# A change to a kernel

A Trainium2 kernel in Tile. Each change is traced through the code before it is run; then its result is given, and at the end why.

## The inputs

From the reference program:

~~~python
D_MODEL = 1024
BATCH = 1
SEQ = 512
DEPTH = 1
DEC_BATCH = 8
DEC_SEQ = 1
PAST_LEN = 4096
PAGE_SIZE = 128
N_RET_HEADS = 4
RET_DK = 256
RET_DV = 512
RET_QK = N_RET_HEADS * RET_DK
RET_V = N_RET_HEADS * RET_DV
CHUNK = 128
ROPE_BASE = 10000.0
CONV_CH = D_MODEL
CONV_WIDTH = 31
CONV_STATE = CONV_WIDTH - 1
D_FF = -(-(8 * D_MODEL) // (3 * 256)) * 256
EPS = 1e-6
SPLITS = [RET_QK, RET_QK, RET_V, RET_V, CONV_CH, CONV_CH, D_MODEL, D_MODEL]
D_IN = sum(SPLITS)
SPLIT_IDX = [int(v) for v in np.cumsum(SPLITS)[:-1]]
kernel_name = "retention_conformer_parallel_decoder_step"
_first_inputs = setup_inputs
_narrow_inputs = setup_inputs
~~~

The reference program's inputs, by name, type and shape:

~~~text
x_prompt: float32 [1, 512, 1024]
x_sample: float32 [8, 1, 1024]
c_prompt: float32 [1, 1024]
c_sample: float32 [8, 1024]
state_ret: float32 [1, 8, 4, 256, 512]
state_conv: float32 [1, 8, 30, 1024]
w_in: float32 [1, 1024, 10240]
w_ada: float32 [1, 1024, 6144]
b_ada: float32 [1, 6144]
g_pre1: float32 [1, 1024]
g_post1: float32 [1, 1024]
g_pre2: float32 [1, 1024]
g_post2: float32 [1, 1024]
conv_w: float32 [1, 31, 1024]
conv_b: float32 [1, 1024]
conv_ln_g: float32 [1, 1024]
conv_ln_b: float32 [1, 1024]
w_conv_out: float32 [1, 1024, 1024]
ret_gn_g: float32 [1, 2048]
w_ret_out: float32 [1, 2048, 1024]
w_out: float32 [1, 1024, 1024]
w_ffn_gate: float32 [1, 1024, 2816]
w_ffn_up: float32 [1, 1024, 2816]
w_ffn_down: float32 [1, 2816, 1024]
~~~

## The kernel

This version passes the check below. Parts that the changes do not touch are left out, as marked.

~~~python
from collections import deque
import numpy as np
import concourse.bass as bass
import concourse.tile as tile
from concourse import mybir
F32 = mybir.dt.float32
F32R = mybir.dt.float32r
I32 = mybir.dt.int32
AF = mybir.ActivationFunctionType
ALU = mybir.AluOpType
AX = mybir.AxisListType
PSUM = bass.MemoryType.PSUM
DRAM = bass.MemoryType.DRAM
P = 128
D = 1024
KT = 8
L = 512
NB = 8
T = L + NB
HT = T // 2
NH = 4
DK = 256
DV = 512
CW = 31
CS = CW - 1
DFF = 2816
NF = DFF // P
PAST = 4096
EPS = 1e-6
MAGIC = float(0x5F3759DF)
T4_BUFS = 44
T2_BUFS = 7
DMA_AHEAD = 2
SPLIT_AHEAD = 8000.0
V_PRE1, V_POST1, V_PRE2, V_POST2, V_CB, V_LNG, V_LNB = (8 * i for i in range(7))
V_GN = 56
V_BADA = 72
V_CW = 120
V_GDEC = 368
V_COLS = 384
C_ONE = 128
C_SEL = 256
C_COLS = 265
def log_gamma():
    f = np.float32
    return np.log(f(1.0) - np.exp(np.linspace(np.log(f(1.0 / 32.0)), np.log(f(1.0 / 512.0)), NH, dtype=f)))
LOG_GAMMA = log_gamma()
GAMMA = [float(np.exp(np.float32(v))) for v in LOG_GAMMA]
class Item:
    after = None
    def __init__(self, pe, post=None, pieces=(), cost=0.0, pre=None):
        self.pe, self.post, self.pieces, self.cost, self.pre = pe, post, list(pieces), cost, pre
class Piece:
    def __init__(self, k, src, shape, split=True):
        self.k, self.src, self.shape, self.want_split = k, src, list(shape), split
        self.raw = self.hi = self.lo = None
    def load(self):
        self.raw = self.k.t4(self.shape)
        self.k.nc.sync.dma_start(self.raw, self.src)
    def split(self):
        if self.want_split:
            self.hi, self.lo = self.k.split(self.raw, self.shape, late=self.k.late_w)
            self.raw = None
class Ctx:
    def __init__(self, tc, pools):
        self.tc, self.nc = tc, tc.nc
        self.big, self.mid, self.small, self.acc, self.ps, self.dram = pools
        self.n = 0
        self.dve_t = 0.0
        self.pe_t = 0.0
        self.hq, self.lq = deque(), deque()
        self.late, self.late_w = [], []
    def _t(self, pool, shape, dt, tag):
        self.n += 1
        return pool.tile(list(shape), dt, tag=tag, name=f"{tag}_{self.n}")
    def t4(self, shape, dt=F32):
        return self._t(self.big, shape, dt, "T4")
    def t2(self, shape, dt=F32):
        return self._t(self.mid, shape, dt, "T2")
    def sm(self, shape, tag, dt=F32):
        return self._t(self.small, shape, dt, tag)
    def pacc(self):
        return self._t(self.acc, [P, 2, 512], F32, "acc")
    def pps(self):
        return self._t(self.ps, [P, 512], F32, "ps")
    def _n(self, ap):
        n = 1
        for s in ap.shape[1:]:
            n *= s
        return n
    def dve(self, ap, rate=0.96, extra=0.0):
        self.dve_t += self._n(ap) / rate + 75 + extra
    def tt(self, out, a, b, op):
        self.dve(out)
        self.nc.vector.tensor_tensor(out=out, in0=a, in1=b, op=op)
    def add(self, out, a, b):
        self.tt(out, a, b, ALU.add)
    def sub(self, out, a, b):
        self.tt(out, a, b, ALU.subtract)
    def mul(self, out, a, b):
        self.tt(out, a, b, ALU.mult)
    def stt(self, out, a, s, b, op0, op1):
        self.dve(out, extra=40)
        self.nc.vector.scalar_tensor_tensor(out=out, in0=a, scalar=s, in1=b, op0=op0, op1=op1)
    def ts(self, out, a, s1, s2, op0, op1=None):
        self.dve(out, rate=1.92, extra=60)
        if op1 is None:
            self.nc.vector.tensor_scalar(out, a, s1, None, op0=op0)
        else:
            self.nc.vector.tensor_scalar(out, a, s1, s2, op0=op0, op1=op1)
    def act(self, out, a, func, bias=None, scale=None):
        kw = {}
        if bias is not None:
            kw["bias"] = bias
        if scale is not None:
            kw["scale"] = scale
        self.nc.scalar.activation(out, a, func, **kw)
    def copy(self, out, a):
        self.nc.scalar.copy(out, a)
    def split(self, raw, shape, tiles=None, late=None):
        if tiles is None:
            tiles = (self.t4(shape, F32R), self.t4(shape, F32R))
        hi, lo = tiles
        self.copy(hi, raw)
        if late is None:
            late = self.late
        late.append(lambda: self.sub(lo, raw, hi.bitcast(F32)))
        return hi, lo
    def settle(self, q):
        while q:
            q.pop(0)()
    def rsqrt(self, m, alloc):
        i1 = alloc(I32)
        self.ts(i1, m.bitcast(I32), 1, None, ALU.logical_shift_right)
        y = alloc(F32)
        self.ts(y.bitcast(I32), i1, -1.0, MAGIC, ALU.mult, ALU.add)
        a = alloc(F32)
        for _ in range(3):
            self.mul(a, y, y)
            self.stt(a, a, -0.5, m, ALU.mult, ALU.mult)
            self.stt(y, a, 1.5, y, ALU.add, ALU.mult)
        return y
    def rsqrt_small(self, ps_ap, n, c):
        m = self.sm([P, 8], "rs_m")[:n, :c]
        self.ts(m, ps_ap, 1.0 / D, EPS, ALU.mult, ALU.add)
        cnt = [0]
        def al(dt):
            cnt[0] += 1
            return self.sm([P, 8], f"rs_{cnt[0]}", dt)[:n, :c]
        return self.rsqrt(m, al)
    def mm(self, out, w, x, start, stop):
        self.nc.tensor.matmul(out, lhsT=w, rhs=x, start=start, stop=stop)
    def task(self, q, cost, fn, tag=None):
        q.append((cost, fn, tag))
    def flush(self, q, tag):
        while any(t[2] == tag for t in q):
            q.popleft()[1]()
    def background(self):
        while True:
            q = self.hq if self.hq else self.lq
            if not q or self.dve_t + (0 if q is self.hq else q[0][0]) > self.pe_t:
                return
            q.popleft()[1]()
            self.settle(self.late)
    def run(self, items, dma_ahead, split_ahead):
        pieces, first = [], {}
        for i, it in enumerate(items):
            for p in it.pieces:
                if p not in first:
                    first[p] = len(pieces)
                    pieces.append(p)
        loaded = done = 0
        tops = [max([first[p] for p in it.pieces], default=-1) + 1 for it in items]
        top = 0
        for i, it in enumerate(items):
            top = max(top, tops[i])
            want = max(top, max(tops[i:i + 2]))
            t, j = 0.0, i + 1
            while j < len(items) and t < split_ahead:
                if tops[j]:
                    want = max(want, min(tops[j], top + 3))
                t += items[j].cost
                j += 1
            while loaded < min(len(pieces), want + dma_ahead):
                pieces[loaded].load()
                loaded += 1
            fresh = done < tops[i]
            while done < min(len(pieces), want):
                pieces[done].split()
                done += 1
# ... lines 191 to 203 left out
            self.dve_t = max(self.dve_t, self.pe_t - 2000.0)
            if self.late and not self.late_w and self.lq:
                self.lq.popleft()[1]()
            self.settle(self.late_w)
            self.settle(self.late)
def layer_body(tc, ins, outs):
    nc = tc.nc
    with tc.tile_pool(name="big", bufs=T4_BUFS) as big, tc.tile_pool(name="mid", bufs=T2_BUFS) as mid, \
            tc.tile_pool(name="small", bufs=1) as small, \
            tc.tile_pool(name="acc", bufs=2, space=PSUM) as acc, \
            tc.tile_pool(name="ps", bufs=4, space=PSUM) as ps, \
            tc.tile_pool(name="dram", bufs=1, space=DRAM) as dram, tc.manual_schedule():
        emit(Ctx(tc, (big, mid, small, acc, ps, dram)), ins, outs)
def halves(ap2d):
    return ap2d.rearrange("p (a b) -> p a b", a=2)
def emit(k, ins, outs):
# ... lines 220 to 231 left out
    X = []
# ... lines 233 to 237 left out
    def ada_src(blk, i):
        return ins["w_ada"][blk, i]
    def ada_finish(blk, src, ncol):
        def pe():
            t = k.pps()
            pe.t = t
            for m in range(4):
                nc.tensor.transpose(t[:, m * 32:m * 32 + ncol], src()[:ncol, m * P:(m + 1) * P], ident[:ncol, :ncol])
        def post():
            o = blk * 4
            v = pe.t.rearrange("p (a b) -> p a b", b=32)[:, 0:4, :]
            bias = vec[:, V_BADA + o:V_BADA + o + 4].unsqueeze(2).to_broadcast([P, 4, 9])
            if ncol == 18:
                r = k.sm([P, 4, 9], "ada_r")
                add(r, v[:, :, 9:18], bias)
                v, bias = r, v
                add(mod[:, o:o + 4, :], v, bias[:, :, 0:9])
            else:
                add(mod[:, o:o + 4, :], v[:, :, 0:9], bias)
        return Item(pe, post, cost=450)
    def ada_item(blk, native=False):
        pcs = [Piece(k, ada_src(blk, i), [P, 2, 512], split=not native) for i in range(4)]
        box = {}
        def post():
            e = k.t2([P, 512])
            n = 9 if native else 18
            k.copy(e[:n, :], box["ps"][:n, :])
            box["e"] = e
        def step(i):
            def pe():
                if i == 0:
                    box["ps"] = k.pps()
                t = box["ps"]
                pc = pcs[i]
                for c in range(2):
                    kt = 2 * i + c
                    if native:
                        k.mm(t[:9, :], cs32[:, kt, :], pc.raw[:, c, :], kt == 0, kt == KT - 1)
                    else:
                        k.mm(t[:18, :], cs[:, kt, :], pc.hi[:, c, :], kt == 0, False)
                        k.mm(t[:18, :], cs[:, kt, :], pc.lo[:, c, :], False, kt == KT - 1)
            return Item(pe, post if i == 3 else None, [pcs[i]], 1720 if native else 870)
        return [step(i) for i in range(4)] + [ada_finish(blk, lambda: box["e"], 9 if native else 18)]
    def fold(t, n, out=None):
        o = out if out is not None else k.t2([P, n])
        add(o, t[:, 0, :], t[:, 1, :])
        return o
    def chunks(n):
        return (104, [104 * i for i in range(5)]) if n == T else (87, [0, 87, 173])
    def token_sums(srcs, n, dst):
        def pe():
            t = k.pps()
            box[dst] = t
            w, starts = chunks(n)
            ss = srcs()
            for c, o in enumerate(starts):
                for i, q in enumerate(ss):
                    k.mm(t[:w, c:c + 1], q[:, o:o + w], ones[:, 0:1], i == 0, i == len(ss) - 1)
        return pe
    def token_rsqrt(n, src, dst, q, tag):
        w, starts = chunks(n)
        def f():
            box[dst] = k.rsqrt_small(box[src][:w, :len(starts)], w, len(starts))
        k.task(q, 1200, f, tag=tag)
    def token_bcast(n, src, dst):
        w, starts = chunks(n)
        def pe():
            t = k.pps() if n == HT else k.pacc().rearrange("p a b -> p (a b)")
            box[dst] = t
            for c, o in enumerate(starts):
                k.mm(t[:, (o if n == HT else P * c):][:, :w], box[src][:, c:c + 1].to_broadcast([w, P]),
                     ident[:w, :w], True, True)
        return pe
    def wide(name):
        r = k.t2([P, T])
        k.copy(r.rearrange("p (c i) -> p c i", c=5), box[name][:, :5 * P].rearrange("p (c i) -> p c i", c=5)[:, :, :104])
        return r
# ... lines 315 to 328 left out
    def col_sum_pe(src, dst, scale_cost=0):
        def pe():
            t = k.pacc()
            box[dst] = t
            for a in range(2):
                k.mm(t[:, a, :HT], ones, box[src][:, a * HT:(a + 1) * HT], True, True)
        return pe
    def x_stats_post():
        token_rsqrt(T, "xs", "xr", k.hq, "xr")
    AM = k.sm([P, KT, 9], "AM")
    def scale_of(dst, gcol, mcol):
        g = vec[:, gcol:gcol + 8].unsqueeze(2).to_broadcast([P, KT, 9])
        k.stt(dst, mod[:, mcol:mcol + 8, :], 1.0, g, ALU.add, ALU.mult)
    H = []
    def scale_x(ps):
        r = box["r"]
        for p in ps:
            xs = X[p][:, :, L:T]
            mul(xs, xs, AM[:, 2 * p:2 * p + 2, 1:9])
            for s in range(2):
                k.stt(X[p][:, s, 0:L], X[p][:, s, 0:L], AM[:, 2 * p + s, 0:1], r[:, 0:L], ALU.mult, ALU.mult)
            mul(xs, xs, r[:, L:T].unsqueeze(1).to_broadcast([P, 2, NB]))
# ... lines 351 to 366 left out
    def xin(S, kt, a):
        hi, lo = S[kt // 2]
        c = slice(a * HT, (a + 1) * HT)
        return hi[:, kt % 2, c], lo[:, kt % 2, c]
# ... lines 371 to 385 left out
    def gemm(src, S, post, n=KT, sides=(0, 1), piece=None):
        pc = piece or Piece(k, src, [P, n, P])
        holder = {}
        pe = gemm_pe(lambda kt: (pc.hi[:, kt, :], pc.lo[:, kt, :]), n, S, holder, sides)
        it = Item(pe, lambda: post(holder["t"]), [pc], n * 3 * 111 * len(sides))
        it.parts = lambda c: [Item(gemm_pe(lambda kt: (pc.hi[:, kt, :], pc.lo[:, kt, :]), n, S, holder, sides, a, b),
                                   it.post if b == n else None, [pc], (b - a) * 3 * 111 * len(sides))
                              for a, b in ((0, c), (c, n))]
        return it
    def win(col):
        return ins["w_in"][col]
    def pv(t):
        return t[:, :, :HT]
    items = []
# ... lines 400 to 413 left out
        def go(i):
            def f():
                mul(h2[i], h2[i], w[:, 15 * i:15 * i + 15].unsqueeze(3).to_broadcast([P, 15, KT, NB]))
            return f
        def rd(i):
            def f():
                k.dve(h2[i])
                nc.vector.tensor_reduce(out=scv if i == 0 else red, in_=h2[i].rearrange("p t k b -> p k b t"),
                                        op=ALU.add, axis=AX.X)
                if i == 1:
                    add(scv, scv, red)
                    add(scv, scv, vec[:, V_CB:V_CB + 8].unsqueeze(2).to_broadcast([P, KT, NB]))
            return f
# ... lines 427 to 431 left out
        def wcol(s, sh):
            c = V_CW + (2 * p + s) * CW + CS - sh
            return vec[:, c:c + 1]
        def first():
            conv[p] = k.t4([P, 2, T])
            c, g = conv[p], glu[p]
            for s in range(2):
                j = 2 * p + s
                k.ts(c[:, s, 0:L], g[:, s, 0:L], wcol(s, 0), vec[:, V_CB + j:V_CB + j + 1], ALU.mult, ALU.add)
                k.stt(c[:, s, L:T], g[:, s, L:T], wcol(s, 0), scv[:, j, :], ALU.mult, ALU.add)
        def tap(sh):
            def f():
                c, g = conv[p], glu[p]
                for s in range(2):
                    k.stt(c[:, s, sh:L], g[:, s, 0:L - sh], wcol(s, sh), c[:, s, sh:L], ALU.mult, ALU.add)
                if sh == CW - 1:
                    del glu[p]
            return f
# ... lines 450 to 452 left out
        def total():
            if p == 0:
                box["lt"] = k.t2([P, T])
                add(box["lt"], conv[0][:, 0, :], conv[0][:, 1, :])
                return
            for s in range(2):
                add(box["lt"], box["lt"], conv[p][:, s, :])
            if p == 3:
                box["lns"] = box["lt"]
# ... lines 462 to 464 left out
        def post_a(t, j=j):
            g = k.t2([P, T])
            k.act(halves(g), pv(t), AF.Sigmoid)
            box["sig"] = g
# ... lines 469 to 503 left out
            def post0(t, nm=nm):
                raw = k.t4([P, 2, T])
                tb = k.t2([P, T])
                mul(halves(raw[:, 0, :]), pv(t), cos)
                mul(halves(tb), pv(t), sin)
                d[nm + "raw"], d[nm + "tb"] = raw, tb
# ... lines 510 to 528 left out
        def pe():
            t, u = k.pps(), k.pps()
            d["rows_ps"], d["qk_ps"] = t, u
            for i, nm in enumerate(("qraw", "kraw")):
                for dt in range(2):
                    nc.tensor.transpose(t[:NB, i * DK + dt * P:i * DK + (dt + 1) * P], d[nm][:, dt, L:T], ident)
            k.mm(u[:, 0:NB], ones, d["qkp"], True, True)
        def post():
            r = k.t2([P, 512])
            k.copy(r[:NB, :], d["rows_ps"][:NB, :])
            nc.gpsimd.dma_start(qk_rows[h], r[:NB, :].rearrange("b (i d) -> b i d", i=2))
            q16 = k.sm([P, NB], "qk16")
            k.ts(q16, d["qk_ps"][:, 0:NB], 1.0 / 16.0, None, ALU.mult)
            d["qk16"] = q16
        return Item(pe, post, cost=900)
    def bcast_rows(h, i, g):
        t = k.t4([P, 4, DK])
        nc.gpsimd.dma_start(t, qk_rows[h][4 * g:4 * g + 4, i, :].unsqueeze(0).to_broadcast([P, 4, DK]))
        return t
# ... lines 548 to 550 left out
        def load(b):
            if b % 4 == 0:
                d["qb", b // 4] = bcast_rows(h, 0, b // 4)
            s0[b] = k.t4([P, 4, DK])
            nc.gpsimd.dma_start(s0[b], ins["sret"][h, b])
        def go(b):
            def f():
                if b + 2 < NB:
                    load(b + 2)
                for vt in range(4):
                    junk = k.t2([P, DK])
                    k.dve_t += 345
                    nc.vector.tensor_tensor_reduce(out=junk, in0=s0[b][:, vt, :], in1=d["qb", b // 4][:, b % 4, :],
                                                   op0=ALU.mult, op1=ALU.add, scale=1.0, scalar=0.0,
                                                   accum_out=d["y0"][:, vt, b:b + 1])
                del s0[b]
            return f
        def total():
            t = k.sm([P, 4, NB], "sg_t")
            mul(t, vsm[:, h], d["qk16"].unsqueeze(1).to_broadcast([P, 4, NB]))
            y = k.sm([P, 4, NB], "sg_y")
            k.stt(y, d["y0"], GAMMA[h] / 16.0, t, ALU.mult, ALU.add)
            d["sy"] = y
        def start():
            d["y0"] = k.sm([P, 4, NB], "y0")
            load(0)
            load(1)
        def queue():
            for b in range(NB):
                k.task(k.hq, 1400, go(b))
            k.task(k.hq, 300, total, tag=f"y0_{h}")
        return Item(start), Item(queue)
    def vb(ap):
        return ap.rearrange("p v b -> p b v")
    def sample_gn1(h):
        d = hd[h]
        def pe():
            u = k.pps()
            d["sps"] = u
            k.mm(u[:, 0:4 * NB], ones, d["sy"].rearrange("p v b -> p (v b)"), True, True)
        def post():
            red = k.sm([P, NB], "sg_r")
            k.dve_t += 120
            nc.vector.tensor_reduce(out=red, in_=vb(d["sps"][:, 0:4 * NB].rearrange("p (v b) -> p v b", v=4)),
                                    op=ALU.add, axis=AX.X)
            k.stt(d["sy"], red.unsqueeze(1).to_broadcast([P, 4, NB]), -1.0 / DV, d["sy"], ALU.mult, ALU.add)
            sq = k.sm([P, 4, NB], "sg_t")
            mul(sq, d["sy"], d["sy"])
            d["ssq"] = sq
# ... lines 600 to 602 left out
        def pe():
            u = k.pps()
            d["sps"] = u
            k.mm(u[:, 0:4 * NB], ones, d["ssq"].rearrange("p v b -> p (v b)"), True, True)
# ... lines 607 to 613 left out
            def al(dt):
                cnt[0] += 1
                return k.sm([P, NB], f"sg_n{cnt[0]}", dt)
# ... lines 617 to 625 left out
            def post(t, vt=vt):
                if vt % 2 == 0:
                    d["v"][vt // 2] = k.t4([P, 2, T])
                v = d["v"][vt // 2]
                k.copy(halves(v[:, vt % 2, :]), pv(t))
                k.copy(vsm[:, h, vt, :], v[:, vt % 2, L:T])
# ... lines 632 to 635 left out
        def pe():
            d["kt_ps"] = [k.pps(), k.pps()]
            for jt in range(4):
                t = d["kt_ps"][jt // 2]
                for dt in range(2):
                    c = (jt % 2) * DK + dt * P
                    nc.tensor.transpose(t[:, c:c + P], d["kraw"][:, dt, jt * P:(jt + 1) * P], ident)
        def post():
            hi, lo = k.t4([P, 4, DK], F32R), k.t4([P, 4, DK], F32R)
            for jt in range(4):
                src = d["kt_ps"][jt // 2][:, (jt % 2) * DK:(jt % 2 + 1) * DK]
                g = vec[:, V_GDEC + 4 * h + jt:V_GDEC + 4 * h + jt + 1]
                k.act(hi[:, jt, :], src, AF.Copy, scale=g)
                k.late.append(lambda jt=jt, src=src, g=g: k.stt(lo[:, jt, :], src, g, hi[:, jt, :].bitcast(F32),
                                                                ALU.mult, ALU.subtract))
            d["kd"] = (hi, lo)
# ... lines 652 to 656 left out
        def pre():
            d["D"] = k.t2([P, L])
            nc.gpsimd.dma_start(d["D"], ins["decay"][h])
# ... lines 660 to 662 left out
            def pe(jt=jt, i0=i0):
                t = k.pps()
                d["s_ps"] = t
                kh, kl = d["k"]
                qh, ql = d["q"]
                n = L - i0
                j = slice(jt * P, (jt + 1) * P)
                for dt in range(2):
                    k.mm(t[:, :n], kh[:, dt, j], qh[:, dt, i0:L], dt == 0, False)
                    k.mm(t[:, :n], kh[:, dt, j], ql[:, dt, i0:L], False, False)
                    k.mm(t[:, :n], kl[:, dt, j], qh[:, dt, i0:L], False, dt == 1)
            def post(jt=jt, o=o):
                n = L - jt * P
                if jt % 2 == 0:
                    d["P"][jt // 2] = (k.t4([P, 2, L], F32R), k.t4([P, 2, L], F32R))
                hi, lo = d["P"][jt // 2]
                r = k.t2([P, L])
                mul(r[:, :n], d["s_ps"][:, o:o + n], d["D"][:, :n])
                c = slice(jt * P, L)
                k.split(r[:, :n], None, (hi[:, jt % 2, c], lo[:, jt % 2, c]))
# ... lines 683 to 689 left out
            def pe(jt=jt):
                t = k.pps()
                d["v_ps"] = t
                for vt in range(4):
                    nc.tensor.transpose(t[:, vt * P:(vt + 1) * P], d["v"][vt // 2][:, vt % 2, jt * P:(jt + 1) * P],
                                        ident)
            def post(jt=jt):
                if jt % 2 == 0:
                    d["V"][jt // 2] = (k.t4([P, 2, DV], F32R), k.t4([P, 2, DV], F32R))
                hi, lo = d["V"][jt // 2]
                k.split(d["v_ps"], None, (hi[:, jt % 2, :], lo[:, jt % 2, :]))
            res.append(Item(pe, post, cost=440))
        return res
    def head_g(h):
        d = hd[h]
        d["g"] = {}
        res = []
        for vt in range(4):
            def post(t, vt=vt):
                if vt % 2 == 0:
                    d["g"][vt // 2] = k.t4([P, 2, T])
                k.act(halves(d["g"][vt // 2][:, vt % 2, :]), pv(t), AF.Silu)
            res.append(gemm(win(32 + 4 * h + vt), H, post))
        return res
    def head_y(h):
        d = hd[h]
        d["y"] = {}
        d["y_ps"] = {}
        res = []
        mv = k.sm([P, 4, 2], "gn_mv")
        for it in range(4):
            def pe(it=it):
                t = k.pps()
                d["y_ps"][it] = t
                c = slice(it * P, (it + 1) * P)
                for jt in range(it + 1):
                    ph, pl = d["P"][jt // 2]
                    vh, vl = d["V"][jt // 2]
                    s = jt % 2
                    k.mm(t, ph[:, s, c], vh[:, s, :], jt == 0, False)
                    k.mm(t, ph[:, s, c], vl[:, s, :], False, False)
                    k.mm(t, pl[:, s, c], vh[:, s, :], False, jt == it)
            def post(it=it):
                st = k.sm([P, 6], "gn_st")
                k.dve_t += 700
                nc.vector.bn_stats(st, d["y_ps"][it])
                nc.vector.bn_aggr(mv[:, it, :], st)
                if it < 3:
                    return
                m = k.sm([P, 4], "gn_m")
                k.ts(m, mv[:, :, 1], EPS, None, ALU.add)
                cnt = [0]
                def al(dt):
                    cnt[0] += 1
                    return k.sm([P, 4], f"gn_n{cnt[0]}", dt)
                r = k.rsqrt(m, al)
                nb = k.sm([P, 4], "gn_b")
                k.stt(nb, mv[:, :, 0], -1.0, r, ALU.mult, ALU.mult)
                for i in range(4):
                    if i % 2 == 0:
                        d["y"][i // 2] = k.t4([P, 2, DV])
                    k.act(d["y"][i // 2][:, i % 2, :], d["y_ps"][i], AF.Identity, bias=nb[:, i:i + 1],
                          scale=r[:, i:i + 1])
            res.append(Item(pe, post, cost=3 * (it + 1) * 216))
        return res
    def head_state(h):
        d = hd[h]
        def pe():
            t = k.pacc()
            d["st_ps"] = t
            kh, kl = d["kd"]
            for dt in range(2):
                c = slice(dt * P, (dt + 1) * P)
                for jt in range(4):
                    vh, vl = d["V"][jt // 2]
                    s = jt % 2
                    k.mm(t[:, dt, :], kh[:, jt, c], vh[:, s, :], jt == 0, False)
                    k.mm(t[:, dt, :], kh[:, jt, c], vl[:, s, :], False, False)
                    k.mm(t[:, dt, :], kl[:, jt, c], vh[:, s, :], False, jt == 3)
        def post():
            s = k.t4([P, 2, DV])
            k.copy(s, d["st_ps"])
            nc.gpsimd.dma_start(outs["ret_p"][h].rearrange("t p v -> p t v"), s)
        return Item(pe, post, cost=5200)
    def head_yt(h):
        d = hd[h]
        d["gated"] = []
        res = []
        for vt in range(4):
            def pe(vt=vt):
                t = k.pps()
                d["yt_ps"] = t
                for it in range(4):
                    nc.tensor.transpose(t[:, it * P:(it + 1) * P], d["y"][it // 2][:, it % 2, vt * P:(vt + 1) * P],
                                        ident)
            def post(vt=vt):
                g = d["g"][vt // 2]
                s = vt % 2
                gn = vec[:, V_GN + 4 * h + vt:V_GN + 4 * h + vt + 1]
                k.stt(g[:, s, 0:L], d["yt_ps"], gn, g[:, s, 0:L], ALU.mult, ALU.mult)
                mul(g[:, s, L:T], g[:, s, L:T], d["sy"][:, vt, :])
                if s == 1:
                    d["gated"].append(k.split(g, [P, 2, T]))
            res.append(Item(pe, post, cost=440))
        return res
    def head_out(h):
        d = hd[h]
        res = []
        for i in range(4):
            pc = Piece(k, ins["w_ret_out"][h, i], [P, 2, 4, P])
            for s in range(2):
                m = 2 * i + s
                holder = {}
                def pe(pc=pc, s=s, holder=holder):
                    gemm_pe(lambda kt: (pc.hi[:, s, kt, :], pc.lo[:, s, kt, :]), 4, d["gated"], holder)()
                def post(m=m, holder=holder):
                    if h == 0:
                        if m % 2 == 0:
                            retacc[m // 2] = k.t4([P, 2, T])
                        k.copy(halves(retacc[m // 2][:, m % 2, :]), pv(holder["t"]))
                    else:
                        r = halves(retacc[m // 2][:, m % 2, :])
                        add(r, pv(holder["t"]), r)
                res.append(Item(pe, post, [pc], 4 * 6 * 111))
        return res
    def ln_mean():
        def post():
            m = k.t2([P, T])
            k.ts(halves(m), pv(box["lm"]), 1.0 / D, None, ALU.mult)
            sq = {}
            def f(p):
                sub(conv[p], conv[p], m.unsqueeze(1).to_broadcast([P, 2, T]))
                sq[p] = k.t4([P, 2, T])
                k.act(sq[p], conv[p], AF.Square)
            def g(p):
                add(sq[0], sq[0], sq.pop(p))
            def fin():
                box["lnv"] = fold(sq[0], T)
            for fn, p in ((f, 0), (f, 1), (f, 2), (g, 1), (f, 3), (g, 2), (g, 3)):
                k.task(k.lq, 1150, lambda fn=fn, p=p: fn(p))
            k.task(k.lq, 620, fin, tag="lnv")
        return Item(col_sum_pe("lns", "lm"), post, cost=870, pre=lambda: k.flush(k.lq, "conv"))
    CO = []
    def ln_var():
        def post():
            b = {}
            b["r"] = wide("lb")
            def f(ps):
                for p in ps:
                    mul(conv[p], conv[p], b["r"].unsqueeze(1).to_broadcast([P, 2, T]))
                for p in ps:
                    for s in range(2):
                        kt = 2 * p + s
                        c = conv[p][:, s, :]
                        k.act(c, c, AF.Silu, bias=vec[:, V_LNB + kt:V_LNB + kt + 1],
                              scale=vec[:, V_LNG + kt:V_LNG + kt + 1])
            later = []
            def g(p):
                CO.append(k.split(conv.pop(p), [P, 2, T], late=later))
            def last(p):
                later.pop(0)()
            k.task(k.lq, 2300, lambda: f((0, 1)))
            k.task(k.lq, 0, lambda: g(0))
            k.task(k.lq, 0, lambda: g(1))
            k.task(k.lq, 1150, lambda: last(0))
            k.task(k.lq, 1150, lambda: last(1))
            k.task(k.lq, 2300, lambda: f((2, 3)))
            k.task(k.lq, 0, lambda: g(2))
            k.task(k.lq, 0, lambda: g(3))
            k.task(k.lq, 1150, lambda: last(2))
            k.task(k.lq, 1150, lambda: last(3), tag="co")
        return [Item(token_sums(lambda: [box["lnv"]], T, "lv"), lambda: token_rsqrt(T, "lv", "lr", k.hq, "lr"),
                     cost=1100, pre=lambda: k.flush(k.lq, "lnv")),
                Item(token_bcast(T, "lr", "lb"), post, cost=1100, pre=lambda: k.flush(k.hq, "lr"))]
    def interleave(*seqs):
        out = []
        for grp in zip(*seqs):
            for g in grp:
                out += g if isinstance(g, list) else [g]
        return out
    for h in range(NH):
        kq, vs, gs = head_kq(h), head_v(h), head_g(h)
        y0a, y0b = sample_y0(h)
        if h == 0:
            items += kq + vs[:1] + [head_rows(h), y0a] + vs[1:3] + [y0b] + vs[3:]
        else:
            yt, ro = head_yt(h - 1), head_out(h - 1)
            items += [kq[0], sample_gn1(h - 1), kq[1], kq[2], sample_gn2(h - 1), kq[3], yt[0], yt[1], vs[0], yt[2],
                      yt[3]]
            items += [vs[1], head_rows(h), y0a, vs[2]] + ro[:4] + [vs[3], y0b] + ro[4:]
        sc, vt = head_scores(h), head_vt(h)
        items += [head_kt(h), sc[0], sc[1], gs[0], sc[2], sc[3], gs[1], vt[0], vt[1], gs[2], vt[2], vt[3], gs[3]]
        if h == 3:
            items.append(ln_mean())
        items += head_y(h)
        items.append(head_state(h))
    def state_unit(h, b):
        box2 = {}
        def go():
            s0, kb = box2["s0"], box["kb", h, b // 4]
            kv = k.t4([P, 4, DK])
            for vt in range(4):
                k.act(kv[:, vt, :], kb[:, b % 4, :], AF.Copy, scale=vsm[:, h, vt, b:b + 1])
            def fin():
                k.stt(s0, s0, GAMMA[h], kv, ALU.mult, ALU.add)
                nc.gpsimd.dma_start(outs["ret_s"][h, b], s0)
            k.late.append(fin)
        def load():
            if b % 4 == 0:
                box["kb", h, b // 4] = bcast_rows(h, 1, b // 4)
            box2["s0"] = k.t4([P, 4, DK])
            nc.gpsimd.dma_start(box2["s0"], ins["sret"][h, b])
        return load, go
    us = [state_unit(h, b) for h in range(NH) for b in range(NB)]
    ns = [0]
    def with_states(seq, limit, step=1):
        out = []
        start = ns[0]
        def state_item(i):
            def pe():
                if i == start:
                    us[i][0]()
                    if i + 1 < limit:
                        us[i + 1][0]()
                if i + 2 < limit:
                    us[i + 2][0]()
                us[i][1]()
            return Item(pe)
        for n, it in enumerate(seq):
            out.append(it)
            if n % step == 0 and ns[0] < limit:
                out.append(state_item(ns[0]))
                ns[0] += 1
        return out
    sgr = {}
    def gr_item(j):
        def post(t):
            if j % 2 == 0:
                sgr[j // 2] = k.t4([P, 2, T])
            k.act(halves(sgr[j // 2][:, j % 2, :]), pv(t), AF.Sigmoid)
        return gemm(win(64 + j), H, post)
    gr = [gr_item(j) for j in range(KT)]
    yt, ro = head_yt(3), head_out(3)
    lv = ln_var()
    seq = [gr[0], sample_gn1(3), gr[1], gr[2], lv[0], sample_gn2(3), gr[3], lv[1], yt[0], yt[1], gr[4], yt[2], yt[3],
           gr[5], gr[6]] + ro + gr[7:]
    MG = []
    sgc = {}
    gcs, cos_ = [], []
    for j in range(KT):
        def post_c(t, j=j):
            if j % 2 == 0:
                sgc[j // 2] = k.t4([P, 2, T])
            k.act(halves(sgc[j // 2][:, j % 2, :]), pv(t), AF.Sigmoid)
        def post_o(t, j=j):
            p, s = j // 2, j % 2
            mc = k.t2([P, T])
            mul(halves(mc), pv(t), halves(sgc[p][:, s, :]))
            r = retacc[p][:, s, :]
            mul(r, r, sgr[p][:, s, :])
            add(r, r, mc)
            if s == 1:
                MG.append(k.split(retacc[p], [P, 2, T]))
                del retacc[p], sgr[p], sgc[p]
        gcs.append(gemm(win(72 + j), H, post_c))
        it = gemm(ins["w_conv_out"][j], CO, post_o)
        if j == 0:
            it.pre = lambda: k.flush(k.lq, "co")
        cos_.append(it)
    fill = deque(ada2[4][:4])
    for b in range(5, 10):
        fill.extend(ada2[b][:1] + ada2[b - 1][4:] + ada2[b][1:4])
    fill.append(ada2[9][4])
    def filled(seq, n):
        out = []
        for it in seq:
            out.append(it)
            if it.pieces:
                for _ in range(n):
                    if fill:
                        out.append(fill.popleft())
        return out
    merge = gcs[:4]
    for j in range(4):
        merge += [cos_[j], gcs[4 + j]]
    merge += cos_[4:]
    items += filled(seq, 1)
    items += with_states(filled(merge, 1), 8, 3)
    items += fill
    fill.clear()
    MX = {}
    XR = []
    run2 = {}
    GT = k.sm([P, KT, 9], "GT")
    AM2 = k.sm([P, KT, 9], "AM2")
    def side(ap, a):
        return ap[..., a * HT:(a + 1) * HT]
    def sq_pair(key, src, a, p, s=None, later=None):
        if s in (None, 0):
            run2[key, a, p] = k.t2([P, 2, HT])
        q = run2[key, a, p]
        k.act(q if s is None else q[:, s, :], src, AF.Square)
        if s in (None, 1) and 0 < p < 3:
            def f():
                add(run2[key, a, 0], run2[key, a, 0], run2.pop((key, a, p)))
            (later or k.late.append)(f)
    def proj_post(store, key, m, sides, gain):
        def post(t):
            if m % 2 == 0 and m // 2 not in store:
                store[m // 2] = k.t4([P, 2, T])
            dst = store[m // 2][:, m % 2, :]
            for a in sides:
                n = HT if a == 0 else L - HT
                o, q = side(dst, a), t[:, a, :HT]
                k.act(o[:, :n], q[:, :n], AF.Copy, scale=gain[:, m, 0:1])
                if a == 1:
                    k.copy(o[:, n:], q[:, n:])
                sq_pair(key, q, a, m // 2, m % 2,
                        later=lambda f: k.task(k.hq, 700, f, tag=f"{key}_{a}_{m}"))
        return post
    def sample_gain(store, gain, p):
        t = store[p][:, :, L:T]
        mul(t, t, gain[:, 2 * p:2 * p + 2, 1:9])
    def load_x():
        for p in range(4):
            x = k.t4([P, 2, T])
            nc.gpsimd.dma_start(x, ins["xT"][:, 2 * p:2 * p + 2, :])
            XR.append(x)
    def sum_pe(key, a):
        return token_sums(lambda: [q[:, s, :] for p in (0, 3) for q in (run2.pop((key, a, p)),) for s in range(2)],
                          HT, f"{key}_{a}")
    def root_items(key, a, post, pre):
        nm = f"{key}_{a}"
        return [Item(sum_pe(key, a), lambda: token_rsqrt(HT, nm, "r" + nm, k.hq, "r" + nm), cost=2500,
                     pre=lambda: k.flush(k.hq, pre)),
                Item(token_bcast(HT, "r" + nm, "b" + nm), post, cost=650, pre=lambda: k.flush(k.hq, "r" + nm))]
    H2 = []
    def post1(a):
        def post():
            b = {}
            def muls(p):
                def f():
                    if a == 1:
                        sample_gain(MX, GT, p)
                    t = side(MX[p], a)
                    mul(t, t, b["r"].unsqueeze(1).to_broadcast([P, 2, HT]))
                return f
            def adds(p, later):
                def f():
                    x = side(XR[p], a)
                    add(x, x, side(MX[p], a))
                    sq_pair("x1", x, a, p, later=later.append)
                return f
            b["r"] = box[f"bmix_{a}"][:, :HT]
            later = []
            k.task(k.hq, 700, muls(0))
            for p in range(4):
                if p < 3:
                    k.task(k.hq, 700, muls(p + 1))
                k.task(k.hq, 700, adds(p, later))
            k.task(k.hq, 1400, lambda: k.settle(later), tag=f"post1_{a}")
        return post
    def pre2(a):
        def post():
            b = {}
            n = HT if a == 0 else L - HT
            def muls(p):
                def f():
                    u = side(MX[p], a)
                    mul(u, side(XR[p], a), b["r"].unsqueeze(1).to_broadcast([P, 2, HT]))
                return f
            def parts(p):
                def f():
                    u = side(MX[p], a)
                    if a == 0:
                        H2.append((k.t4([P, 2, T], F32R), k.t4([P, 2, T], F32R)))
                    hi, lo = (side(q, a) for q in H2[p])
                    for s in range(2):
                        kt = 2 * p + s
                        k.act(hi[:, s, :n], u[:, s, :n], AF.Identity, bias=mod[:, 24 + kt, 0:1],
                              scale=AM2[:, kt, 0:1])
                    w = k.t2([P, 2, HT])
                    if a == 1:
                        mul(w[:, :, n:], u[:, :, n:], AM2[:, 2 * p:2 * p + 2, 1:9])
                    for s in range(2):
                        kt = 2 * p + s
                        k.ts(w[:, s, :n], u[:, s, :n], AM2[:, kt, 0:1], mod[:, 24 + kt, 0:1], ALU.mult, ALU.add)
                    if a == 1:
                        add(w[:, :, n:], w[:, :, n:], mod[:, 24 + 2 * p:26 + 2 * p, 1:9])
                        k.copy(hi[:, :, n:], w[:, :, n:])
                    b[p] = lambda: sub(lo, w, hi.bitcast(F32))
                return f
            b["r"] = box[f"bx1_{a}"][:, :HT]
            k.task(k.hq, 700, muls(0))
            for p in range(4):
                if p < 3:
                    k.task(k.hq, 700, muls(p + 1))
                k.task(k.hq, 700, parts(p))
                if p:
                    k.task(k.hq, 700, lambda p=p: b[p - 1]())
            k.task(k.hq, 700, lambda: b[3](), tag=f"pre2_{a}")
        return post
    def gains():
        mul(GT, mod[:, 16:24, :], vec[:, V_POST1:V_POST1 + 8].unsqueeze(2).to_broadcast([P, KT, 9]))
        scale_of(AM2, V_PRE2, 32)
    load_it = Item(load_x, gains)
    wpc = [Piece(k, ins["w_out"][j], [P, KT, P]) for j in range(KT)]
    def wout(j, sides):
        return gemm(None, MG, proj_post(MX, "mix", j, sides, GT), sides=sides, piece=wpc[j])
    def hflush(tag):
        return lambda: k.flush(k.hq, tag)
    items.append(load_it)
    for j in range(KT):
        items.append(wout(j, (0,)))
    wb = [wout(j, (1,)) for j in range(KT)]
    sa, sx = root_items("mix", 0, post1(0), "mix_0_5"), root_items("x1", 0, pre2(0), "post1_0")
    sb = root_items("mix", 1, post1(1), "mix_1_5")
    items += wb[:1] + sa[:1] + wb[1:2] + sa[1:] + wb[2:5] + sx[:1] + wb[5:6] + sx[1:] + wb[6:] + sb[:1]
    tail_sb = sb[1:]
    ACT = {}
    NLAG = 4
    def ffn(f, sides, pcs):
        def post_g(t):
            g = k.t2([P, T])
            if len(sides) == 2:
                k.act(halves(g), pv(t), AF.Silu)
            else:
                k.act(side(g, sides[0]), t[:, sides[0], :HT], AF.Silu)
            box["sg"] = g
        def post_u(t):
            p, s = f // 2, f % 2
            if p not in ACT:
                ACT[p] = (k.t4([P, 2, T], F32R), k.t4([P, 2, T], F32R))
            hi, lo = ACT[p]
            g = box["sg"]
            if len(sides) == 2:
                mul(halves(g), pv(t), halves(g))
                k.split(g, None, (hi[:, s, :], lo[:, s, :]))
            else:
                a = sides[0]
                mul(side(g, a), t[:, a, :HT], side(g, a))
                k.split(side(g, a), None, (side(hi[:, s, :], a), side(lo[:, s, :], a)))
        return [gemm(None, H2, post_g, sides=sides, piece=pcs[0]),
                gemm(None, H2, post_u, sides=sides, piece=pcs[1])]
    fpc = [(Piece(k, ins["w_gate"][f], [P, KT, P]), Piece(k, ins["w_up"][f], [P, KT, P])) for f in range(NF)]
    for f in range(NLAG):
        its = ffn(f, (0,), fpc[f])
        if f == 0:
            its[0].pre = hflush("pre2_0")
            sy = root_items("x1", 1, pre2(1), "post1_1")
            its = its[:1] + tail_sb + its[1:]
        items += its
        if f == 2:
            items[-1:-1] = sy[:1]
            items += sy[1:]
    for f in range(NLAG):
        its = ffn(f, (1,), fpc[f])
        if f == 0:
            its[0].pre = hflush("pre2_1")
        items += its
    fill.extend(ada2[10][:4] + ada2[11][:1] + ada2[10][4:] + ada2[11][1:])
    items += with_states(filled([it for f in range(NLAG, NF) for it in ffn(f, (0, 1), fpc[f])], 1), len(us))
    Y = {}
    def down(m, sides, pcs):
        holder = {}
        post = proj_post(Y, "y", m, sides, GT2)
        res = []
        for c, pc in enumerate(pcs):
            def pe(c=c, pc=pc):
                if c == 0:
                    holder["t"] = k.pacc()
                t = holder["t"]
                for i in range(pc.shape[1]):
                    kt = 8 * c + i
                    for a in sides:
                        xh, xl = xin(ACT, kt, a)
                        k.mm(t[:, a, :HT], pc.hi[:, i, :], xh, kt == 0, False)
                        k.mm(t[:, a, :HT], pc.hi[:, i, :], xl, False, False)
                    for a in sides:
                        k.mm(t[:, a, :HT], pc.lo[:, i, :], xin(ACT, kt, a)[0], False, kt == NF - 1)
            res.append(Item(pe, (lambda: post(holder["t"])) if c == len(pcs) - 1 else None, [pc],
                            pc.shape[1] * 3 * 111 * len(sides)))
        return res
    def down_pieces(m):
        return [Piece(k, ins["w_down"][m][:, 8 * i:min(NF, 8 * i + 8), :], [P, min(8, NF - 8 * i), P])
                for i in range(3)]
    GT2 = k.sm([P, KT, 9], "GT2")
    def gains2():
        mul(GT2, mod[:, 40:48, :], vec[:, V_POST2:V_POST2 + 8].unsqueeze(2).to_broadcast([P, KT, 9]))
    def final(a):
        def post():
            r = box[f"by_{a}"][:, :HT]
            if a == 1:
                for p in range(4):
                    sample_gain(Y, GT2, p)
            def last(p):
                t, x = side(Y[p], a), side(XR[p], a)
                add(x, x, t)
                nc.sync.dma_start(outs["yT"][:, 2 * p:2 * p + 2, a * HT:(a + 1) * HT], x)
            for p in range(4):
                t = side(Y[p], a)
                mul(t, t, r.unsqueeze(1).to_broadcast([P, 2, HT]))
                if p:
                    last(p - 1)
            last(3)
        return post
    dp = [down_pieces(m) for m in range(KT)]
    items.append(Item(gains2))
    for m in range(KT - 2):
        items += down(m, (0, 1), dp[m])
    for m in range(KT - 2, KT):
        items += down(m, (0,), dp[m])
    da = root_items("y", 0, final(0), "y_0_5")
    db = root_items("y", 1, final(1), "y_1_5")
    b6, b7 = (down(m, (1,), dp[m]) for m in range(KT - 2, KT))
    items += b6[:1] + da[:1] + b6[1:2] + da[1:] + b6[2:] + b7 + db
    k.run(items, DMA_AHEAD, SPLIT_AHEAD)
    while k.lq:
        k.lq.popleft()[1]()
_IN_ORDER = ["xT", "cT", "vec", "cst", "w_ada", "w_in", "rope", "decay", "sconv", "sret", "w_ret_out", "w_conv_out",
             "w_out", "w_gate", "w_up", "w_down"]
_OUT_SHAPES = {
    "yT": (P, KT, T),
    "ret_p": (NH, 2, P, DV),
    "ret_s": (NH, NB, P, 4, DK),
    "conv_p": (P, KT, CS),
    "conv_s": (P, CS, KT, NB),
}
def _layouts(i):
    f = np.float32
    a = {n: np.asarray(v) for n, v in i.items()}
    xcat = np.concatenate([a["x_prompt"].reshape(L, D), a["x_sample"].reshape(NB, D)], 0)
    ccat = np.concatenate([a["c_prompt"].reshape(1, D), a["c_sample"].reshape(NB, D)], 0)
    def fm(m):
        return m.reshape(-1, KT, P).transpose(2, 1, 0)
    def tiles(w):
        n, m = w.shape
        return w.reshape(n // P, P, m // P, P).transpose(2, 1, 0, 3)
    def col(v):
        return v.reshape(-1, P).T
    lg = LOG_GAMMA.astype(f)
    n = np.arange(P, dtype=f)
    gdec = np.stack([np.exp(lg[h] * (f(L - 1) - (jt * P + n))) for h in range(NH) for jt in range(4)], 1).astype(f)
    cw = a["conv_w"][0].T.reshape(KT, P, CW).transpose(1, 0, 2).reshape(P, KT * CW)
    vec = np.concatenate([col(a[nm][0]) for nm in ("g_pre1", "g_post1", "g_pre2", "g_post2", "conv_b", "conv_ln_g",
                                                   "conv_ln_b", "ret_gn_g", "b_ada")] + [cw, gdec], 1)
    cst = np.zeros((P, C_COLS), f)
    cst[:, 0:P] = np.eye(P)
    cst[:, C_ONE:C_ONE + P] = 1.0
    for r in range(18):
        cst[r, C_SEL + r % 9] = 1.0
    inv = (10000.0 ** (-np.arange(0, DK, 2) / DK)).astype(f)
    pos = np.concatenate([np.arange(L), np.full(NB, PAST)]).astype(f)
    ang = inv[:, None] * pos[None, :]
    rope = np.stack([np.cos(ang), np.sin(ang)], 1).astype(f)
    df = np.arange(L)[None, :] - np.arange(P)[:, None]
    decay = np.stack([np.where(df >= 0, np.exp(lg[h] * np.maximum(df, 0).astype(f)), 0.0) / 16.0
                      for h in range(NH)]).astype(f)
    out = {
        "xT": fm(xcat), "cT": fm(ccat), "vec": vec, "cst": cst,
        "w_ada": a["w_ada"][0].reshape(4, 2, P, 12, 512).transpose(3, 0, 2, 1, 4),
        "w_in": tiles(a["w_in"][0]),
        "rope": rope, "decay": decay,
        "sconv": a["state_conv"][0].reshape(NB, CS, KT, P).transpose(3, 1, 2, 0),
        "sret": a["state_ret"][0].reshape(NB, NH, DK, 4, P).transpose(1, 0, 4, 3, 2),
        "w_ret_out": a["w_ret_out"][0].reshape(NH, 4, P, 4, 2, P).transpose(0, 3, 2, 4, 1, 5),
        "w_conv_out": tiles(a["w_conv_out"][0]),
        "w_out": tiles(a["w_out"][0]),
        "w_gate": tiles(a["w_ffn_gate"][0]),
        "w_up": tiles(a["w_ffn_up"][0]),
        "w_down": tiles(a["w_ffn_down"][0]),
    }
    return {nm: np.ascontiguousarray(out[nm]) for nm in _IN_ORDER}
def _returns(r):
    y = r["yT"].transpose(2, 1, 0).reshape(T, D)
    return (
        np.ascontiguousarray(y[:L]).reshape(1, L, D),
        np.ascontiguousarray(y[L:]).reshape(NB, 1, D),
        r["ret_p"].reshape(1, 1, NH, DK, DV),
        np.ascontiguousarray(r["ret_s"].transpose(1, 0, 4, 3, 2)).reshape(1, NB, NH, DK, DV),
        np.ascontiguousarray(r["conv_p"].transpose(2, 1, 0)).reshape(1, 1, CS, D),
        np.ascontiguousarray(r["conv_s"].transpose(3, 1, 2, 0)).reshape(1, NB, CS, D),
    )
def kernel(**inputs):
    import concourse.bacc as _bacc
    import concourse.tile as _tile
    from concourse.bass_utils import run_bass_kernel_spmd as _run
    nc = _bacc.Bacc("TRN2", target_bir_lowering=False, num_devices=1)
    arrays = _layouts(inputs)
    ins = {n: nc.dram_tensor(n, v.shape, mybir.dt.from_np(v.dtype), kind="ExternalInput").ap()
           for n, v in arrays.items()}
    outs = {n: nc.dram_tensor(n, s, F32, kind="ExternalOutput").ap() for n, s in _OUT_SHAPES.items()}
    with _tile.TileContext(nc) as tc:
        layer_body(tc, ins, outs)
    r = _run(nc, [arrays], core_ids=[0])
    return _returns(r.results[0])
~~~

## The check

Each version is built for the chip and then run in the instruction-level simulator with its race detector on. The run must end, and the outputs must be finite and agree with the reference within bounds. A version can fail by a data race, a semaphore race, a deadlock, NaN or inf, wrong values, a read of memory that it has not written, or a refusal by the build. The simulator fills memory that was never written with NaN and refuses most reads of bytes that still belong to an earlier tile. Tile gives a tile its slot at its first write; tiles of one tag take their slots in the order in which the code first writes them, while other ready work may be reordered; a deadlock over slots is found when the kernel is built.

## Change 1, to the kernel above

~~~diff
--- before.py
+++ after.py
@@ -902,7 +902,7 @@
         return load, go
     us = [state_unit(h, b) for h in range(NH) for b in range(NB)]
     ns = [0]
-    def with_states(seq, limit, step=1):
+    def with_states(seq, limit):
         out = []
         start = ns[0]
         def state_item(i):
@@ -915,9 +915,10 @@
                     us[i + 2][0]()
                 us[i][1]()
             return Item(pe)
+        left = limit - start
         for n, it in enumerate(seq):
             out.append(it)
-            if n % step == 0 and ns[0] < limit:
+            if n * left // len(seq) < (n + 1) * left // len(seq):
                 out.append(state_item(ns[0]))
                 ns[0] += 1
         return out
@@ -974,7 +975,7 @@
         merge += [cos_[j], gcs[4 + j]]
     merge += cos_[4:]
     items += filled(seq, 1)
-    items += with_states(filled(merge, 1), 8, 3)
+    items += with_states(filled(merge, 1), 8)
     items += fill
     fill.clear()
     MX = {}
@@ -1107,7 +1108,7 @@
     items += wb[:1] + sa[:1] + wb[1:2] + sa[1:] + wb[2:5] + sx[:1] + wb[5:6] + sx[1:] + wb[6:] + sb[:1]
     tail_sb = sb[1:]
     ACT = {}
-    NLAG = 4
+    NLAG = 5
     def ffn(f, sides, pcs):
         def post_g(t):
             g = k.t2([P, T])
~~~

### Trace

1. Hunks in order.
   - `with_states` loses `step`.
   - It gains `left = limit - start`, and a state item is placed where `n * left // len(seq) < (n + 1) * left // len(seq)`. This touches the T4 tiles of `state_unit` and the DRAM writes to `outs["ret_s"]`.
   - The merge call drops its 3.
   - `NLAG` goes from 4 to 5, so five `fpc` pairs are used one side at a time. This touches T4 (44 slots), `ACT`, and the length of the last `with_states` sequence.

2. Does NLAG = 5 overfill T4 in the side-0 pass?
   - A one-sided gemm costs 8*3*111 = 2664. The order is G0, tail, U0, G1, U1, G2, sy0, U2, sy1, G3, U3, G4, U4.
   - `want` follows `min(tops[j], top + 3)` within 8000. At U2 it is 9 with 11 loaded, and at G3 it is 10 with 12 loaded.
   - At G3 the live tiles are: nine split pieces 18, raws of 10, 11 and 12 make 3, new hi/lo 2, XR 4, MX 4, H2 8, ACT 4. The total is 43.
   - After the raw of piece 10 dies, 42 remain. U4 then writes `ACT[2]`, giving 44 even with every MX tile alive.
   - 44 slots exist, so these lines fit with none spare.

3. Does the side-1 pass go over?
   - Its first item flushes `pre2_1`, which ends MX, so 40 remain. Each finished f gives back four.
   - At G3' the lookahead reaches piece 11 at t = 7992, when f = 0..2 are already free. That closes the question.

4. Do the merge states still number eight?
   - `fill` holds 4 + 5*5 + 1 = 30 items. `seq` has 16 items with pieces (8 `gr`, 8 `ro`) and takes 16 of them.
   - `merge` has 16 gemms plus the 14 left, so `len(seq)` is 30.
   - With left = 8 the floor rises at n = 3, 7, 11, 14, 18, 22, 26, 29. That is eight states, the last at 29, and `ns[0]` becomes 8.
   - The old places were n = 0, 3, ..., 21. The new ones run later, after `H` has had its last read. At the middle of merge about three `s0` tiles are held in both layouts. `gemm_pe` and part of `run` are left out, so no exact total is formed there.

5. Do the last states number 24?
   - The call uses `limit = len(us)` = 32 and start = 8, so left = 24.
   - `fill` gets 4 + 1 + 1 + 4 = 10 ada items; `ada_item` returns four steps and a finish.
   - The gemms are f = 5..10, two each, so 12. `filled(..., 1)` puts one ada item behind each of the first ten, giving `len(seq)` = 22.
   - At n = 0: 0 < 24//22 = 1, so state 8 is placed. At n = 10: 240//22 = 10 < 264//22 = 12, so one state is placed although the floor rises by two. At n = 21: 504//22 = 22 < 24, so state 29 is placed.
   - The `if` appends one item at most per n. Twenty-two states, 8 to 29, are placed and `ns[0]` ends at 30.
   - With NLAG = 4 the sequence was 14 + 10 = 24 long, so one per item was exactly enough.

6. Does anything else run states 30 and 31?
   - State 28 calls `us[30][0]()` and state 29 calls `us[31][0]()`, but these are only loads. `us[i][1]()` is called for i itself only.
   - No later `with_states` call exists. The write `nc.gpsimd.dma_start(outs["ret_s"][h, b], s0)` sits in `fin` of `go`, so `ret_s[3, 6]` and `ret_s[3, 7]` are never written.

7. Do the two orphan loads block anything? Each `s0` is written by its DMA and has no reader, so nothing waits for a value from it. For the same f, the ACT count and the one state per item match the old schedule, so T4 pressure in this phase does not grow.

8. How do the missing blocks show? No instruction in the kernel reads `ret_s`; the host returns it through `_returns`. Memory never written holds NaN, so the fifth output has NaN in head 3, samples 6 and 7. This is an output fault, not a refused read inside the kernel.

9. Weighing: the T4 total of exactly 44 is tight but fits by the printed lines. The missing two states are certain on every schedule. The forecast is a build that goes through and a run that ends with NaN in `ret_s`.

Verdict before the run: it produces NaN or inf (chance of passing: 3 in 100).

### Result

The version passed the check.

## Why change 1 passed

A near version produced NaN or inf:

~~~text
output 0 (1, 512, 1024): relative error 1.861e-06 (under 2e-2 is asked for); farthest at (0, 275, 246): 10.207344055175781 for 10.207414627075195
output 1 (8, 1, 1024): relative error 2.210e-06 (under 2e-2 is asked for); farthest at (6, 0, 877): 7.454513072967529 for 7.4544358253479
output 2 (1, 1, 4, 256, 512): relative error 7.025e-07 (under 2e-2 is asked for); farthest at (0, 0, 3, 255, 182): -101.24889373779297 for -101.25080871582031
output 3 (1, 8, 4, 256, 512): relative error nan (under 2e-2 is asked for); farthest at (0, 6, 3, 0, 0): nan for 34.90257263183594; 262144 of 4194304 elements are not finite
[cut]
~~~

From that version to this one:

~~~diff
--- before.py
+++ after.py
@@ -903,5 +903,5 @@
     us = [state_unit(h, b) for h in range(NH) for b in range(NB)]
     ns = [0]
-    def with_states(seq, limit, step=1):
+    def with_states(seq, limit):
         out = []
         start = ns[0]
@@ -916,7 +916,8 @@
                 us[i][1]()
             return Item(pe)
+        left = limit - start
         for n, it in enumerate(seq):
             out.append(it)
-            if n % step == 0 and ns[0] < limit:
+            if n * left // len(seq) < (n + 1) * left // len(seq):
                 out.append(state_item(ns[0]))
                 ns[0] += 1
@@ -975,5 +976,5 @@
     merge += cos_[4:]
     items += filled(seq, 1)
-    items += with_states(filled(merge, 1), 8, 3)
+    items += with_states(filled(merge, 1), 8)
     items += fill
     fill.clear()
@@ -1149,5 +1150,5 @@
         items += its
     fill.extend(ada2[10][:4] + ada2[11][:1] + ada2[10][4:] + ada2[11][1:])
-    items += with_states(filled([it for f in range(NLAG, NF) for it in ffn(f, (0, 1), fpc[f])], 1), len(us), 2)
+    items += with_states(filled([it for f in range(NLAG, NF) for it in ffn(f, (0, 1), fpc[f])], 1), len(us))
     Y = {}
     def down(m, sides, pcs):
~~~

The place most likely to break is whether every state unit gets a slot in the last `with_states` call, since only `go` stores to `outs["ret_s"]`. `NF = DFF // P` is 2816 / 128 = 22, so f = 5..21 gives 17 × 2 = 34 gemms, plus 10 ada items: `len(seq)` is 44. `left` is 32 − 8 = 24, below 44, so `if n * left // len(seq) < (n + 1) * left // len(seq):` rises by at most one per item and exactly 24 times. The first state follows n = 1 and the last, state 31, follows n = 43. The merge call places 8 over 30 items.

The near version has the same 44 items but step 2: only even n qualify, 22 states, 8 to 29. States 30 and 31 are head 3, samples 6 and 7. Its message names (0, 6, 3, 0, 0) and counts 262144 = 2 × 256 × 512 bad elements, the first element and the size of those two blocks. The deciding rule comes from the code: one append per n, so slots must reach `left`. That unwritten output reads as NaN comes from the check's description.

T4 pressure is settled only by the run: the build found no slot deadlock. The exact margin is not shown.

On a chip. No chip run of this version is shown, and a pass in the simulator leaves that open.

The trace in hindsight. Step 5 went wrong: "The gemms are f = 5..10, two each, so 12" took `NF` as 11. The printed `DFF = 2816`, `P = 128` and `NF = DFF // P` give 22, which makes `len(seq)` 44, not 22; no floor rises by two. Its claim that the old sequence was "14 + 10 = 24 long" is false too: 18 × 2 + 10 = 46. Steps 6, 8 and 9 follow from that count, so their missing blocks do not exist here; they describe the near version's fault by accident. Step 8 also calls `ret_s` the fifth output; in `_returns` it is the fourth, output 3.

Step 7 is false as well. The old schedule placed one state behind each of the first 24 items; the new one spreads 24 over 44, so late states meet a fuller `ACT` (up to 22 tiles, beside 8 of `H2` and 4 of `XR`). T4 pressure late in this phase therefore grows, and the step closed it unchecked. Step 4's eight merge states recount correctly, but its claim that the new ones run after `H` has had its last read is false. The last gemm on `H`, `gcs[7]`, stands at n = 22 of the filled merge, so the states at n = 3, 7, 11, 14 and 18 come before it.

To carry over. When a change spreads work items over a sequence, compute the sequence length from the printed constants and check that the number of placements equals the number of units, because a unit that is loaded but never run leaves its output block unwritten.
